# A change to a kernel

A Trainium2 kernel in raw Bass. Each change is traced through the code before it is run; then its result is given, and at the end why.

## The inputs

From the reference program:

~~~python
D_MODEL = 1024
BATCH = 1
SEQ = 256
DEPTH = 1
CHUNK = 64
CONV_A_GROUPS = 8
CONV_A_GROUP_DIM = D_MODEL // 16
CONV_A_DIM = CONV_A_GROUPS * CONV_A_GROUP_DIM
CONV_A_WIDTH = 3
DN_HEADS = 4
DN_HEAD_DIM = D_MODEL // 8
DN_DIM = DN_HEADS * DN_HEAD_DIM
DN_CONV_WIDTH = 4
MIX_DIM = CONV_A_DIM + DN_DIM
IN_PROJ_DIM = 3 * CONV_A_DIM + 4 * DN_DIM + 2 * DN_HEADS
N_GROUPS = 4
EXPERTS_PER_GROUP = 8
N_EXPERTS = N_GROUPS * EXPERTS_PER_GROUP
TOP_K = 2
EXPERT_FF = D_MODEL // 2
MOE_BLOCK = 128
EPS = 1e-6
DEPTH_2 = 2
N_EVEN = (DEPTH_2 + 1) // 2
N_ODD = DEPTH_2 // 2
RET_HEADS = 4
RET_DV = D_MODEL // 2 // RET_HEADS
RET_DK = RET_DV
ROPE_BASE = 10000.0
GLA_HEADS = 4
GLA_DV = D_MODEL // 2 // GLA_HEADS
GLA_DK = GLA_DV // 2
GLA_RANK = 16
GLA_TAU = 16.0
AB_IN = sum(AB_SIZES)
HGRN_DK = 128
HGRN_HEADS = D_MODEL // HGRN_DK
HGRN_DV = D_MODEL // HGRN_HEADS
C_IN = 4 * D_MODEL
D_FF = ((8 * D_MODEL // 3 + 255) // 256) * 256
N_EXPERTS_2 = 8
_drawn_inputs = setup_inputs
def setup_inputs(seed=0):
    out = dict(first_inputs(seed))
    for name, value in second_inputs(seed + 1).items():
        if name != "x":
            out[name + "_2"] = value
    return out
def setup_inputs(seed=0):
    import zlib
    import numpy as np
    out = dict(_drawn_inputs(seed))
    spreads = {}
    factors = {'norm_mix_g_2': 2.91,
     'norm_ffn_g_2': 9.13,
     'final_norm_g_2': 8.076,
     'gla_b_a2_2': 4.074,
     'ret_norm_g_2': 22.853,
     'gla_norm_g_2': 8.0,
     'hgrn_lb_logits_2': 8.0,
     'hgrn_norm_g_2': 30.417}
    for name, (base, spread) in spreads.items():
        noise = np.random.default_rng([zlib.crc32(name.encode()), seed]).standard_normal(out[name].shape)
        drawn = base * np.exp(spread * noise) if base else spread * noise
        out[name] = __import__('jax').numpy.asarray(drawn.astype(out[name].dtype))
    for name, factor in factors.items():
        out[name] = (out[name] * factor).astype(out[name].dtype)
    return out
~~~

## The kernel

This version passes the check below. Parts that the changes do not touch are left out, as marked.

~~~python
from contextlib import ExitStack
import concourse.bass as bass
from concourse import mybir
import numpy as np
F32 = mybir.dt.float32
F32R = mybir.dt.float32r
I32 = mybir.dt.int32
ALU = mybir.AluOpType
ACT = mybir.ActivationFunctionType
AX_X = mybir.AxisListType.X
EXP_LN = "natural_log_exp_and_others"
P = 128
T = 256
# ... lines 14 to 34 left out
C_EYE, C_GROUP, C_CAUSAL, C_BEFORE, C_IOTA, C_ROT = (n * P for n in range(6))
# ... lines 36 to 74 left out
        both = p // (2 * s) == f // (2 * s)
# ... lines 76 to 90 left out
def is_large(i):
    return isinstance(i, int) and 0 <= i < LOOP_FROM and ITEMS[i][1] == 96
# ... lines 93 to 105 left out
def program(nc, known, A):
    found = {}
    ctx = ExitStack()
    with ctx:
# ... lines 110 to 132 left out
        psum = ctx.enter_context(nc.psum_tensor("psum", [P, 8, 512], F32))
        eye = consts[:, C_EYE:C_EYE + P]
        group_ones = consts[:, C_GROUP:C_GROUP + P]
        causal = consts[:, C_CAUSAL:C_CAUSAL + P]
        before = consts[:, C_BEFORE:C_BEFORE + P]
# ... lines 138 to 151 left out
        def bank(b, n=1):
            return psum[:, b:b + n, :].rearrange("p b c -> p (b c)")
# ... lines 154 to 175 left out
        S = {s: steps(f"{s}_scalar") for s in stages}
# ... lines 177 to 179 left out
        for m in ("moe1", "moe2"):
            moe_sems[m] = {w: sem(f"{m}_{w}") for w in (
                "gate_done", "up_done", "silu_done", "hidden_done", "hiddenT_done", "hiddenT_kept",
                "down_done", "y_kept", "shareT_done", "shareT_kept", "spread_done", "spread_added",
# ... lines 184 to 253 left out
        def _(sp):
# ... lines 255 to 291 left out
            def one(e):
                return slice(e, e + 1) if isinstance(e, int) else bass.ds(e, 1)
# ... lines 294 to 342 left out
            def positions():
                sp.wait_ge(moe_sems["moe1"]["spread_added"], trips1 * 8 + 5)
                sp.dma_start(a_pos, A["positions"]).then_inc(loaded_positions, 16)
            send_part("two", TWO, after_moe1, positions)
            def moe2_load(e, at):
                what, b, n = LOADS2[at]
                c0, Q = BLOCKS2[b]
                e = slice(e, e + 1) if isinstance(e, int) else bass.ds(e, 1)
# ... lines 351 to 422 left out
        def normed(dve, st, after=lambda r: None):
# ... lines 424 to 439 left out
        def tokens_hi(act, st):
            for r in range(4):
                act.wait_ge(*V[st].at(f"h{r}"))
                nc.scalar.activation(quarter(tok[0], r), quarter(hT, r), ACT.Copy).then_inc(*S[st].step())
# ... lines 444 to 469 left out
        def weights_hi_of(act, st, part, name, quarters, before=None):
# ... lines 471 to 473 left out
            for q in quarters:
# ... lines 475 to 477 left out
                nc.scalar.activation(w_hi[:, :, c], w[:, :, c], ACT.Copy).then_inc(*S[st].step())
# ... lines 479 to 630 left out
        def mixer1_tensor(pe):
# ... lines 632 to 680 left out
            for h in range(H4):
                for t in range(NT):
                    mm = nc.tensor.matmul(inst(bank(4, 2), h, t), bv[:, h, t:t + 1].to_broadcast([P, P]), eye,
# ... lines 684 to 707 left out
            def by_rows(name, x, b0):
                for h in range(H4):
                    for t in range(NT):
                        mm = nc.tensor.transpose(inst(bank(b0, 2), h, t), inst(x, h, t), eye)
# ... lines 712 to 801 left out
        def mixer1_scalar(act):
# ... lines 803 to 823 left out
            def keep(name, out, func=ACT.Copy, parts=range(2)):
# ... lines 825 to 878 left out
            nc.scalar.activation(m1_X, bank(4, 2), ACT.Copy).then_inc(*s.step())
            s.name("X0")
            for n in range(1, len(LEVELS)):
                for half in range(2):
# ... lines 883 to 887 left out
                    nc.scalar.activation(m1_U[:, half * 512:(half + 1) * 512], bank(4 + half), ACT.Copy)\
# ... lines 889 to 893 left out
            nc.scalar.activation(m1_wT, bank(0, 2), ACT.Copy).then_inc(*s.step())
# ... lines 895 to 921 left out
        def mixer1_vector(dve):
# ... lines 923 to 1035 left out
            nc.vector.scalar_tensor_tensor(blocks(m1_Y), blocks(m1_Y), -1.0, spread(eye), ALU.mult, ALU.add)\
# ... lines 1037 to 1125 left out
        x_pick, x_share, x_shareT = (carve(r_base + 256 * n, 256) for n in range(3))
# ... lines 1127 to 1162 left out
        def route_quarter(pe, m, r):
# ... lines 1164 to 1184 left out
            for t in range(NT):
                for k in (2 * r, 2 * r + 1):
                    mm = nc.tensor.transpose(bank(4 + 2 * t + r // 2)[:, k % 4 * P:(k % 4 + 1) * P],
                                             hT[:, k, t * P:(t + 1) * P], eye)
# ... lines 1189 to 1206 left out
        def route_scalar(act, m, waits):
# ... lines 1208 to 1218 left out
            for half in range(2):
                for t in range(NT):
# ... lines 1221 to 1223 left out
                    if m.groups:
                        nc.scalar.activation(row.rearrange("p (k b c) -> p k b c", k=KC, b=KC)[:, :, 4 * half:4 * half + 4, :],
                                             bank(4 + 2 * t + half).rearrange("p (b c k) -> p k b c", b=4, k=KC),
                                             ACT.Copy, scale=by_token_).then_inc(*s.step())
                    else:
                        nc.scalar.activation(row[:, half * 512:half * 512 + 512], bank(4 + 2 * t + half),
                                             ACT.Copy, scale=by_token_).then_inc(*s.step())
# ... lines 1231 to 1322 left out
                for t in range(NT):
                    do(nc.vector.scalar_tensor_tensor(m.by_pass(m.slot)[:, t], numbers.unsqueeze(2).to_broadcast([P, m.passes, n]),
                                                      -float(m.slots), g2[:, t, :].unsqueeze(1).to_broadcast([P, m.passes, n]),
                                                      ALU.mult, ALU.add))
                do(nc.vector.reduce_max(w[:, 534:535], tokens_of, AX_X))
                over = w[:, 560:560 + m.passes - 1]
                do(nc.vector.scalar_tensor_tensor(over, numbers[:, 1:], float(m.slots),
                                                  w[:, 534:535].to_broadcast([P, m.passes - 1]), ALU.mult, ALU.is_lt))
            else:
                square = [P, n, n]
                key, rank, count, inner = (w[:, 700 + 8 * x:708 + 8 * x] for x in range(4))
                onehot, part = (w[:, 740 + n * n * x:740 + n * n * (x + 1)].rearrange("p (j e) -> p j e", j=n)
                                for x in range(2))
                def per_item(out, per_expert):
                    do(nc.vector.tensor_tensor(part, onehot, per_expert.unsqueeze(1).to_broadcast(square), ALU.mult))
                    do(nc.vector.reduce_sum(out, part, AX_X))
                do(nc.vector.scalar_tensor_tensor(key, tokens_of, 8.0, consts[:, C_KEY:C_KEY + n],
                                                  ALU.mult, ALU.add))
                do(nc.vector.tensor_tensor(part, key.unsqueeze(1).to_broadcast(square),
                                           key.unsqueeze(2).to_broadcast(square), ALU.is_gt))
                do(nc.vector.reduce_sum(rank, part, AX_X))
                do(nc.vector.tensor_tensor(onehot, consts[:, C_RANK:C_RANK + n].unsqueeze(2).to_broadcast(square),
                                           rank.unsqueeze(1).to_broadcast(square), ALU.is_equal))
                per_item(inner, consts[:, C_IOTA:C_IOTA + n])
                do(nc.vector.tensor_copy(expert_of[0:1, :], inner[0:1, :]))
                do(nc.vector.tensor_copy(key, tokens_of))
                per_item(count, key)
                base = consts[:, C_BASE:C_BASE + m.passes * n].rearrange("p (s j) -> p s j", s=m.passes)
                for t in range(NT):
                    per_item(inner, g2[:, t, :])
                    do(nc.vector.tensor_tensor(m.by_pass(m.slot)[:, t], inner.unsqueeze(1).to_broadcast([P, m.passes, n]),
                                               base, ALU.subtract))
                    per_item(inner, gt[:, t, :])
                    do(nc.vector.tensor_copy(m.by_pass(m.gate)[:, t], inner.unsqueeze(1).to_broadcast([P, m.passes, n])))
                more = [P, m.passes - 1, n]
                beyond = w[:, 870:870 + (m.passes - 1) * n].rearrange("p (s j) -> p s j", s=m.passes - 1)
                do(nc.vector.tensor_tensor(beyond, count.unsqueeze(1).to_broadcast(more), base[:, 1:, :], ALU.is_gt))
                over = w[:, 560:560 + m.passes - 1]
                do(nc.vector.reduce_max(over, beyond, AX_X))
            do(nc.vector.reduce_sum(w[:, 540:541], over, AX_X))
            nc.vector.tensor_scalar(m.cell, w[0:1, 540:541], 1.0, float(m.iters), ALU.add, ALU.mult)\
                .then_inc(*v.step())
            v.name("trips")
            dve.wait_ge(*v.last())
            if g:
                gate_values()
                every = [P, NT, m.passes, n]
                do(nc.vector.tensor_copy(m.by_pass(m.gate), gt.unsqueeze(2).to_broadcast(every)))
        PC = 2 * C1
        q_Xg, q_hidT = x_Xg[:, 0:KC * PC], x_hidT[:, 0:4 * PC]
        q_silu, q_hid, q_y, q_shareT = (a[0:PC, :] for a in (x_silu, x_hid, x_y, x_shareT))
        def pick_block(a, t, x, stride=PC):
            return a[:, t * stride + x * C1:t * stride + (x + 1) * C1]
        def moe_tensor(pe, m):
            sem_, per, C = m.sem, m.per, m.slots
            s, v = S[m.st], V[m.st]
            def gather(i):
                pe.wait_ge(sem_["pick_ready"], i + 2)
                pe.wait_ge(sem_["gathered_kept"], i + 1)
                for k in range(KC):
                    for t in range(NT):
                        mm = nc.tensor.matmul(bank(7)[:, k * PC:(k + 1) * PC],
                                              r_hrow[:, t * D + k * P:t * D + (k + 1) * P],
                                              x_pick[:, t * PC:(t + 1) * PC], start=(t == 0), stop=(t == NT - 1))
                mm.then_inc(sem_["gathered"], 1)
            def gate_up(j, p):
                i = j * 2 + p
                pe.wait_ge(sem_["gathered_kept"], i + 2)
                pe.wait_ge(sem_["hidden_done"], i + 1)
                w = [at.rearrange("p (k n) -> p k n", n=FF1) for at in gate_at + up_at[p]]
                for half in range(2):
                    for x in range(2):
                        pe.wait_ge(gate_landed[x][half], 16 * (i + 1))
                        pe.wait_ge(up_landed[p][x][half], 16 * (j + 1))
                    for k in range(4 * half, 4 * half + 4):
                        for s in range(4):
                            x = s % 2
                            mm = nc.tensor.matmul(bank(0)[s * C:(s + 1) * C, :],
                                                  q_Xg[:, k * PC + x * C:k * PC + (x + 1) * C], w[s][:, k, :],
                                                  start=(k == 0), stop=(k == KC - 1))
# ... lines 1403 to 1415 stand in the diff
                    for j in range(2):
                        k = 2 * r + j
                        mm = nc.tensor.matmul(bank(5 - r % 2)[:, j * T:(j + 1) * T], q_y[:, k * P:(k + 1) * P],
                                              q_shareT, start=True, stop=True)
                    mm.then_inc(sem_["spread_done"], 1)
            def down(j, p):
                i = j * 2 + p
                pe.wait_ge(sem_["hidden_done"], i + 2)
                pe.wait_ge(sem_["hiddenT_kept"], i + 1)
                for f in range(4):
                    mm = nc.tensor.transpose(bank(6)[:, f * P:(f + 1) * P], x_hid[:, f * P:(f + 1) * P], eye)
                mm.then_inc(sem_["hiddenT_done"], 1)
                w = [at.rearrange("p (f n) -> p f n", n=D) for at in (down_at[p], down_at[2])]
                pe.wait_ge(down_landed[p], 16 * (j + 1))
                pe.wait_ge(down_landed[2], 16 * (i + 1))
                pe.wait_ge(sem_["y_kept"], i + 1)
                pe.wait_ge(sem_["hiddenT_kept"], i + 2)
                for f in range(4):
                    for half in range(2):
                        for x in range(per):
                            at = half * PC + x * C
                            mm = nc.tensor.matmul(bank(2)[at:at + C, :], q_hidT[:, f * PC + x * C:f * PC + (x + 1) * C],
                                                  w[x][:, f, half * 512:(half + 1) * 512],
                                                  start=(f == 0), stop=(f == 3))
                mm.then_inc(sem_["down_done"], 1)
            for w, first in (("up_done", 3), ("shareT_done", 2), ("spread_done", 5), ("gathered", 1),
                             ("hiddenT_done", 1), ("down_done", 1)):
                pe.sem_inc(sem_[w], first)
            pe.wait_ge(*s.at("hrow"))
            gather(0)
            pe.wait_ge(*v.at("trips"))
            n = m.trip_count(pe)
# ... lines 1448 to 1464 stand in the diff
            v = V[m.st]
            def silu(i):
                act.wait_ge(sem_["up_done"], i * 2 + 5)
                act.wait_ge(sem_["hidden_done"], i + 1)
                nc.scalar.activation(q_silu.rearrange("p (f c) -> p f c", f=4),
                                     bank(0)[0:PC, :].rearrange("p (c f) -> p f c", f=4), ACT.Silu)\
                    .then_inc(sem_["silu_done"], 1)
# ... lines 1472 to 1478 stand in the diff
            def keep_hidden(i):
                act.wait_ge(sem_["hiddenT_done"], i + 2)
                act.wait_ge(sem_["down_done"], i + 1)
                nc.scalar.activation(q_hidT.rearrange("p (f c) -> p f c", f=4),
                                     bank(6).rearrange("p (f c) -> p f c", f=4)[:, :, 0:PC], ACT.Copy)\
                    .then_inc(sem_["hiddenT_kept"], 1)
            def keep_y(i):
                act.wait_ge(sem_["down_done"], i + 2)
                act.wait_ge(sem_["spread_done"], i * 4 + 5)
# ... lines 1488 to 1511 stand in the diff
            def pick(i):
                for t in range(NT):
                    for x in range(per):
                        at = i * per + (per + x)
                        col = slice(at, at + 1) if isinstance(at, int) else bass.ds(at, 1)
                        ins = nc.vector.tensor_scalar(pick_block(x_pick, t, x), consts[:, C_IOTA:C_IOTA + C],
                                                      m.slot[:, t, col], None, ALU.is_equal)
                ins.then_inc(sem_["pick_ready"], 1)
            def share(i):
                for t in range(NT):
                    for x in range(per):
                        at = i * per + x
                        col = slice(at, at + 1) if isinstance(at, int) else bass.ds(at, 1)
                        ins = nc.vector.tensor_scalar(pick_block(x_share, t, x, P), consts[:, C_IOTA:C_IOTA + C],
                                                      m.slot[:, t, col], m.gate[:, t, col], ALU.is_equal, ALU.mult)
                ins.then_inc(sem_["share_ready"], 1)
            def hidden(i):
                dve.wait_ge(sem_["silu_done"], i + 2)
                dve.wait_ge(sem_["hiddenT_done"], i + 1)
                nc.vector.tensor_tensor(q_hid.rearrange("p (f c) -> p f c", f=4),
                                        q_silu.rearrange("p (f c) -> p f c", f=4),
                                        bank(0)[PC:2 * PC, :].rearrange("p (c f) -> p f c", f=4), ALU.mult)\
                    .then_inc(sem_["hidden_done"], 1)
            def add_spread(i, after=lambda r: None):
                for r in range(4):
                    dve.wait_ge(sem_["spread_done"], i * 4 + r + 2)
                    x = xT[:, 2 * r:2 * r + 2, :]
                    nc.vector.tensor_tensor(x, x, bank(5 - r % 2).rearrange("p (b t) -> p b t", t=T), ALU.add)\
                        .then_inc(sem_["spread_added"], 1)
                    after(r)
            for w, first in (("share_ready", 2), ("hidden_done", 1), ("spread_added", 5)):
                dve.sem_inc(sem_[w], first)
            nc.vector.memset(x_share, 0.0)
            nc.vector.memset(x_hid, 0.0).then_inc(sem_["start"], 1)
# ... lines 1546 to 1567 stand in the diff
            nc.vector.memset(weights[:, :, 0:4], 1.0).then_inc(*V["mix2"].step())
            nc.vector.tensor_tensor(weights[:, :, 4:8], param("final_g", 8).unsqueeze(2).to_broadcast([P, KC, 4]),
                                    param("final_g", 8).unsqueeze(2).to_broadcast([P, KC, 4]), ALU.mult)\
                .then_inc(*V["mix2"].step())
            V["mix2"].name("n_weights")
            dve.wait_ge(*V["mix2"].last())
            dve.wait_ge(sem_["spread_added"], n * 4 + 1)
            add_spread(n, lambda r: with_gain(dve, "mix2", n_gain, r, (sem_["spread_added"], n * 4 + r + 2)))
        MAIN, MORE = 64, 32
        TOGETHER = {0: (1, 2, 3), 3: (4, 5, 6)}
        WIDE = 256
        z_Xg = carve(o_Xg, KC * WIDE)
        z_picks = carve_r(0, NT * WIDE)
        z_pick_one = carve_r(8032, 256)
        z_hrow = (hT_r[0][:, :], carve_r(2400, NT * D))
        z_y = (carve_r(1024, D), carve_r(o_y, D))
        z_sel = carve_r(8032 + 512, T)
        z_gate, z_gate_upper, z_gate_more = (carve(2304 + n, 1) for n in range(3))
        z_silu, z_hid, z_hidT_0 = (carve(hi_at + 2 * CHUNK + 1536 * n, 1536) for n in range(3))
        z_hidT = [[z_hidT_0[:, 512 * j:512 * (j + 1)] for j in range(3)],
                  [carve(at, BLOCKS2[1][1]) for at in (512, 6496, 8944)]]
        def slots_of(i):
            return C2 if is_large(i) else MAIN
        def groups_next(i):
            return isinstance(i, int) and i in TOGETHER
        def group_of(i):
            return [n for n, items in enumerate(TOGETHER.values()) if i in items] if isinstance(i, int) else []
        def at_in_group(i):
            for items in TOGETHER.values():
                if isinstance(i, int) and i in items:
                    return sum(slots_of(n) for n in items if n < i)
            return 0
        def gathered_at(i, part):
            if group_of(i):
                return 8 + 4 * group_of(i)[0] + part
            return 6 + part if isinstance(i, int) else i * 2 + (2 + part)
        def all_gathered(i):
            return gathered_at(i, 3 if group_of(i) else 1)
        def has_previous(i):
            return not isinstance(i, int) or i > 0
        def moe2_items(eng, body):
            body(0)
            eng.wait_ge(*V[M2.st].at("trips"))
            n = M2.trip_count(eng)
            for i in range(1, LOOP_FROM):
                body(i)
            with nc.Fori(LOOP_FROM, n, engines=[eng.engine], hint_back_edge=True) as i:
                body(i)
            return n
        def gather_bank(i):
            return 3 if isinstance(i, int) else 0
        def column(i):
            return slice(i, i + 1) if isinstance(i, int) else bass.ds(i, 1)
        def by_row(ap, Q):
            return ap.rearrange("p (f c) -> p c f", c=Q // P)
        def by_chunk(ap, Q):
            return ap.rearrange("p (c f) -> p c f", c=Q // P)
        def y_parts(i, half):
            upper = slice(half * MAIN, (half + 1) * MAIN)
            yield ((slice(0, MAIN), slice(half * 512, (half + 1) * 512)), bank(6)[upper, :],
                   (z_gate, z_gate_upper)[half][upper, :])
            if is_large(i):
                for q in (2 * half, 2 * half + 1):
                    rows_ = slice(q * MORE, (q + 1) * MORE)
                    yield ((slice(MAIN, C2), slice(q * 256, (q + 1) * 256)), bank(7)[rows_, 0:256],
                           z_gate_more[rows_, :])
        def moe2_tensor(pe):
            m = M2
            sem_ = m.sem
            e, s, v = E[m.st], S[m.st], V[m.st]
            def gather_first():
                pe.wait_ge(sem_["pick_ready"], 6)
                for r in range(2):
                    for k in range(4 * r, 4 * r + 4):
                        for t in range(NT):
                            mm = nc.tensor.matmul(bank(gather_bank(0) + r)[:, (k % 4) * C2:(k % 4 + 1) * C2],
                                                  r_hrow[:, t * D + k * P:t * D + (k + 1) * P],
                                                  x_pick[:, t * C2:(t + 1) * C2], start=(t == 0), stop=(t == NT - 1))
                    mm.then_inc(sem_["gathered"], 1)
            def gather_one(i):
# ... lines 1648 to 1692 left out
            def share_transposed(i):
                pe.wait_ge(sem_["share_ready"], i + 2)
                for t in range(NT):
                    mm = nc.tensor.transpose(bank(5)[:, t * P:(t + 1) * P], x_share[:, t * P:(t + 1) * P], eye)
                mm.then_inc(sem_["shareT_done"], 1)
            def spread_back(i, following=lambda r: None, looped=False):
                pe.wait_ge(sem_["shareT_kept"], i + 2)
                K = C2 if looped or is_large(i - 1) else MAIN
                for r in range(4):
                    if r % 2 == 0:
                        pe.wait_ge(y_lo_kept, i * 2 + r // 2)
                    if r >= 2:
                        pe.wait_ge(sem_["spread_added"], i * 4 + r)
# ... lines 1706 to 1713 left out
            def hidden_transposed(i, b):
# ... lines 1715 to 1717 left out
                for j in range(3 if is_large(i) else 2):
                    for c in range(Q // P):
                        mm = nc.tensor.transpose(bank(b0 + j)[:, c * P:(c + 1) * P],
                                                 z_hid[:, j * 512 + c * P:j * 512 + (c + 1) * P], eye)
# ... lines 1722 to 1750 left out
            def item(i):
                pe.wait_ge(sem_["silu_done"], i * 2 + 1)
                if not isinstance(i, int):
# ... lines 1754 to 1756 left out
                if has_previous(i):
                    spread_back(i, looped=not isinstance(i, int))
                gate_or_up(i, "g", 0, range(4, 8))
                pe.wait_ge(sem_["spread_added"], i * 4 + 5)
# ... lines 1761 to 1763 left out
                if isinstance(i, int) and i == 0:
# ... lines 1765 to 1768 left out
                share_transposed(i + 1)
                down(i, 0, (0, 1))
                pe.wait_ge(sem_["shareT_kept"], i + 3)
# ... lines 1772 to 1781 left out
            for w, first in (("shareT_done", 2), ("spread_done", 5), ("gathered", 5), ("hiddenT_done", 1)):
# ... lines 1783 to 1793 left out
        def moe2_scalar(act):
# ... lines 1795 to 1805 left out
            def keep_gathered(i):
                C = slots_of(i)
                for r in range(2):
                    act.wait_ge(sem_["gathered"], gathered_at(i, r))
                    kept = z_Xg[:, 4 * r * WIDE:4 * (r + 1) * WIDE].rearrange("p (k c) -> p k c", k=4)[:, :, 0:C]
                    out = bank(gather_bank(i) + r)[:, 0:4 * C2].rearrange("p (k c) -> p k c", k=4)[:, :, 0:C]
                    nc.scalar.activation(kept, out, ACT.Copy).then_inc(sem_["gathered_kept"], 1)
            def keep_group(i):
                for r in range(4):
                    act.wait_ge(sem_["gathered"], gathered_at(TOGETHER[i][0], r))
                    nc.scalar.activation(z_Xg[:, 2 * r * WIDE:2 * (r + 1) * WIDE], bank(3 + r % 3), ACT.Copy)\
                        .then_inc(sem_["gathered_kept"], 1)
            def keep_hidden(i, b):
# ... lines 1819 to 1821 left out
                for j in range(3 if is_large(i) else 2):
                    ins = nc.scalar.activation(z_hidT[b][j][:, 0:Q], bank(b0 + j)[:, 0:Q], ACT.Copy)
                ins.then_inc(sem_["hiddenT_kept"], 1)
            def keep_y(i):
                act.wait_ge(moe2_used, (i + 1) * len(LOADS2))
                act.wait_ge(sem_["spread_done"], i * 4 + 5)
                act.wait_ge(sem_["shareT_kept"], i + 3)
                for half in range(2):
                    for to, from_, by in y_parts(i, half):
                        ins = nc.scalar.activation(z_y[0][to], from_, ACT.Copy, scale=by)
                    ins.then_inc(sem_["y_kept"], 1)
            def item(i):
                if not isinstance(i, int):
                    keep_gathered(i)
# ... lines 1836 to 1844 left out
            keep_gathered(0)
            nc.scalar.activation(z_hrow[0], r_hrow, ACT.Copy).then_inc(*S[m.st].step())
# ... lines 1847 to 1855 left out
        def moe2_vector(dve):
# ... lines 1857 to 1874 left out
            def share(i):
                C = slots_of(i - 1)
                dve.wait_ge(sem_["shareT_done"], i + 1)
                if not isinstance(i, int):
                    for t in range(NT):
                        nc.vector.memset(x_share[:, t * P + MAIN:t * P + C2], 0.0)
                for t in range(NT):
                    ins = nc.vector.tensor_scalar(x_share[:, t * P:t * P + C], consts[:, C_IOTA:C_IOTA + C],
                                                  m.slot[:, t, column(i)], m.gate[:, t, column(i)],
                                                  ALU.is_equal, ALU.mult)
                ins.then_inc(sem_["share_ready"], 1)
            def hidden(i, b):
                Q = BLOCKS2[b][1]
                dve.wait_ge(sem_["silu_done"], i * 2 + b + 2)
                dve.wait_ge(*gate_up_used(i, "u", b))
                dve.wait_ge(sem_["hiddenT_done"], i * 2 + b + 1)
                for j in range(3 if is_large(i) else 2):
                    at = slice(j * 512, j * 512 + Q)
                    ins = nc.vector.tensor_tensor(by_chunk(z_hid[:, at], Q), by_chunk(z_silu[:, at], Q),
                                                  by_row(bank(3 + j)[:, 0:Q], Q), ALU.mult)
                ins.then_inc(sem_["hidden_done"], 1)
            def add_spread(i, after=lambda r: None):
                for r in range(4):
                    dve.wait_ge(sem_["spread_done"], i * 4 + r + 2)
                    x = xT[:, 2 * r:2 * r + 2, :]
                    nc.vector.tensor_tensor(x, x, bank(3 + r % 2).rearrange("p (b t) -> p b t", t=T), ALU.add)\
                        .then_inc(sem_["spread_added"], 1)
                    after(r)
            def keep_share(i):
                dve.wait_ge(sem_["shareT_done"], i + 2)
                nc.vector.reduce_sum(z_gate, bank(5)[:, 0:T], AX_X).then_inc(share_summed, 1)
                nc.vector.tensor_scalar(z_sel, bank(5)[:, 0:T], 0.0, None, ALU.is_gt)
                dve.wait_ge(share_summed, i)
                for q in range(4):
                    nc.vector.tensor_copy(z_gate_more[q * MORE:(q + 1) * MORE, :], z_gate[MAIN:C2, :])
                nc.vector.tensor_copy(z_gate_upper[MAIN:2 * MAIN, :], z_gate[0:MAIN, :])\
                    .then_inc(sem_["shareT_kept"], 1)
            def keep_y(i):
                dve.wait_ge(sem_["shareT_kept"], i + 3)
# ... lines 1914 to 1919 left out
            def item(i):
                if groups_next(i):
                    pick_group(i)
                if not isinstance(i, int):
                    dve.wait_ge(sem_["gathered"], all_gathered(i))
                if not isinstance(i, int) or i + 1 == LOOP_FROM:
# ... lines 1926 to 1928 left out
                hidden(i, 0)
                share(i + 1)
                keep_share(i + 1)
                hidden(i, 1)
                keep_y(i)
            for w, first in (("share_ready", 2), ("hidden_done", 1), ("spread_added", 5), ("shareT_kept", 2)):
                dve.sem_inc(sem_[w], first)
            dve.sem_inc(y_lo_kept, 1)
            nc.vector.memset(x_share, 0.0).then_inc(sem_["start"], 1)
            dve.wait_ge(sem_["start"], 1)
            n = moe2_items(dve, item)
            dve.wait_ge(sem_["spread_added"], n * 4 + 1)
            add_spread(n, lambda r: with_gain(dve, "final", param("final2_g", 8), r,
                                              (sem_["spread_added"], n * 4 + r + 2)))
# ... lines 1943 to 2022 left out
        def gated_scalar_rows(act, x):
            s = S[x.st]
            for b in range(x.N // 512):
                act.wait_ge(*E[x.st].at(f"{x.tag}kr{b}"))
                for half in range(2):
                    nc.scalar.activation(c_kd[half][:, b * 512:(b + 1) * 512], bank(bank_of("kr") + b), ACT.Copy,
# ... lines 2029 to 2088 left out
        def take_scores(dve, x, n):
# ... lines 2090 to 2092 left out
            if n == 0:
                nc.vector.tensor_tensor(blocks(c_AT), blocks(bank(b0, 2)), spread(eye), ALU.mult).then_inc(*v.step())
# ... lines 2095 to 2102 left out
        def k_rows(pe, x, k, b0=4):
            e = E[x.st]
            for b in range(x.N // 512):
                for j in range(4):
                    mm = nc.tensor.transpose(bank(b0 + b)[:, j * P:(j + 1) * P],
                                             k[:, b * 512 + j * P:b * 512 + (j + 1) * P], eye)
# ... lines 2109 to 2202 left out
        def keep_banks(act, st, name, names, base, out, func=ACT.Copy, scale=1.0, parts=range(2)):
# ... lines 2204 to 2220 left out
        def mixer2_tensor(pe):
# ... lines 2222 to 2235 left out
            for n, (steps_of, name, cols_) in enumerate(((V, "n_both", n_second), (S, "n_first", n_first))):
                pe.wait_ge(*steps_of[st].at(name))
                for t in range(NT):
                    mm = nc.tensor.matmul(bank(5 - n)[:, t * P:(t + 1) * P],
                                          cols_[:, 8 * t:8 * t + 1].to_broadcast([P, P]), eye,
# ... lines 2241 to 2299 left out
        def mixer2_scalar(act, waits):
# ... lines 2301 to 2340 left out
            for half, (name, out, scale) in enumerate((("bqk_0", b_q, 64 ** -0.5), ("bqk_1", b_k, 1.0))):
                round_next(act, st, "two", PROJ2, "bqk", half)
                act.wait_ge(*e.at(name))
                nc.scalar.activation(out, bank(2 * (B2 % 2) + half), ACT.Copy, scale=scale).then_inc(*s.step())
                s.name(name)
                if half == 0:
                    act.wait_ge(*e.at("low"))
                    nc.scalar.activation(b_low[0:16, :], bank(6)[0:16, 0:T], ACT.Copy).then_inc(*s.step())
# ... lines 2349 to 2373 left out
            for b in range(2):
                act.wait_ge(*e.at(f"akr{b}"))
                for half in range(2):
                    for h in (2 * b, 2 * b + 1):
                        nc.scalar.activation(c_kd[half][:, h * T:(h + 1) * T],
                                             bank(4 + b)[:, (h % 2) * T:(h % 2 + 1) * T], ACT.Copy,
# ... lines 2380 to 2567 left out
        def ffn_scalar(act):
            st = "ffn"
            e, s, v = E[st], S[st], V[st]
            def split(n):
# ... lines 2572 to 2575 left out
                nc.scalar.activation(hi, src, ACT.Copy).then_inc(*s.step())
                s.name(f"w_hi{n}")
            def hidden_hi(c):
# ... lines 2579 to 2581 left out
                nc.scalar.activation(f_hid_hi[c % 2], f_hid[c % 2], ACT.Copy).then_inc(*s.step())
# ... lines 2583 to 2847 left out
        def _(act):
# ... lines 2849 to 2851 left out
            mixer2_scalar(act, [(moe_sems["moe1"]["spread_added"], n * 4 + x) for x in range(2, 6)])
# ... lines 2853 to 2856 left out
            final_scalar(act, [(moe_sems["moe2"]["spread_added"], n * 4 + x) for x in range(2, 6)])
# ... lines 2858 to 2915 left out
    core = {"target_bir_lowering": False, "num_devices": 1, "dynamic_dma_scratch_size": 1024}
# ... lines 2917 to 2922 left out
~~~

## The check

Each version is built for the chip and then run in the instruction-level simulator with its race detector on. The run must end, and the outputs must be finite and agree with the reference within bounds. A version can fail by a data race, a semaphore race, a deadlock, NaN or inf, wrong values, a read of memory that it has not written, or a refusal by the build. The simulator fills memory that was never written with NaN and refuses most reads of bytes that still belong to an earlier tile.

## Change 1, to the kernel above

~~~diff
--- before.py
+++ after.py
@@ -1403,13 +1403,14 @@
                     mm.then_inc(sem_["up_done"], 1)
             def share_transposed(i):
                 pe.wait_ge(sem_["share_ready"], i + 2)
-                pe.wait_ge(sem_["spread_added"], i * 4 + 1)
+                pe.wait_ge(sem_["shareT_kept"], i + 1)
                 for t in range(NT):
-                    mm = nc.tensor.transpose(bank(4)[:, t * P:(t + 1) * P], x_share[:, t * P:(t + 1) * P], eye)
+                    mm = nc.tensor.transpose(bank(3)[:, t * P:(t + 1) * P], x_share[:, t * P:(t + 1) * P], eye)
                 mm.then_inc(sem_["shareT_done"], 1)
             def spread_back(i):
                 pe.wait_ge(sem_["y_kept"], i + 1)
                 pe.wait_ge(sem_["shareT_kept"], i + 2)
+                pe.wait_ge(sem_["spread_added"], i * 4 + 1)
                 for r in range(4):
                     if r >= 2:
                         pe.wait_ge(sem_["spread_added"], i * 4 + r)
@@ -1448,17 +1449,17 @@
             pe.wait_ge(sem_["start"], 1)
             def pair(j, p):
                 if not isinstance(j, int) or p:
-                    share_transposed(j * 2 + p)
+                    gather(j * 2 + p)
+                gate_up(j, p)
+                if not isinstance(j, int) or p:
                     spread_back(j * 2 + p)
-                gate_up(j, p)
-                gather(j * 2 + (p + 1))
+                share_transposed(j * 2 + (p + 1))
                 down(j, p)
             for p in range(2):
                 pair(0, p)
             with nc.Fori(1, n, engines=[pe.engine], hint_back_edge=True) as j:
                 for p in range(2):
                     pair(j, p)
-            share_transposed(n * 2)
             spread_back(n * 2)
         def moe_scalar(act, m):
             sem_ = m.sem
@@ -1472,7 +1473,7 @@
             def keep_share(i):
                 act.wait_ge(sem_["shareT_done"], i + 2)
                 act.wait_ge(sem_["spread_done"], i * 4 + 1)
-                nc.scalar.activation(q_shareT, bank(4)[0:PC, 0:T], ACT.Copy).then_inc(sem_["shareT_kept"], 1)
+                nc.scalar.activation(q_shareT, bank(3)[0:PC, 0:T], ACT.Copy).then_inc(sem_["shareT_kept"], 1)
             def keep_gathered(i):
                 act.wait_ge(sem_["gathered"], i + 2)
                 nc.scalar.activation(q_Xg, bank(7), ACT.Copy).then_inc(sem_["gathered_kept"], 1)
@@ -1488,24 +1489,21 @@
                 nc.scalar.activation(q_y[:, 0:512], bank(2)[0:PC, :], ACT.Copy)
                 nc.scalar.activation(q_y[:, 512:1024], bank(2)[PC:2 * PC, :], ACT.Copy).then_inc(sem_["y_kept"], 1)
             def pair(i):
+                keep_gathered(i)
                 silu(i)
+                keep_share(i + 1)
                 keep_hidden(i)
-                keep_gathered(i + 1)
                 keep_y(i)
             for w, first in (("silu_done", 1), ("shareT_kept", 2), ("gathered_kept", 1), ("hiddenT_kept", 1),
                              ("y_kept", 1)):
                 act.sem_inc(sem_[w], first)
             act.wait_ge(*v.at("trips"))
             n = m.trip_count(act)
-            keep_gathered(0)
-            pair(0)
-            keep_share(1)
-            pair(1)
+            for p in range(2):
+                pair(p)
             with nc.Fori(1, n, engines=[act.engine], hint_back_edge=True) as j:
                 for p in range(2):
-                    keep_share(j * 2 + p)
                     pair(j * 2 + p)
-            keep_share(n * 2)
             return n * 2
         def moe_vector(dve, m):
             sem_, per, C = m.sem, m.per, m.slots
@@ -1546,22 +1544,19 @@
             dve.wait_ge(sem_["start"], 1)
             n = m.trip_count(dve)
             def pair(i):
-                if not isinstance(i, int) or i:
-                    dve.wait_ge(sem_["shareT_done"], i + 1)
-                    share(i)
                 dve.wait_ge(sem_["gathered"], i + 2)
                 pick(i + 1)
+                dve.wait_ge(sem_["shareT_done"], i + 2)
+                share(i + 1)
+                hidden(i)
                 if not isinstance(i, int) or i:
                     add_spread(i)
-                hidden(i)
             for p in range(2):
                 pair(p)
             with nc.Fori(1, n, engines=[dve.engine], hint_back_edge=True) as j:
                 for p in range(2):
                     pair(j * 2 + p)
             n = n * 2
-            dve.wait_ge(sem_["shareT_done"], n + 1)
-            share(n)
             nc.vector.tensor_tensor(n_gain[:, 0:KC], param("final_g", 8), param("mix2_g", 8), ALU.mult)\
                 .then_inc(*V["mix2"].step())
             weights = n_weights[:, 0:64].rearrange("p (k n) -> p k n", n=8)
~~~

### Trace

1. Hunks in order.
   - `share_transposed`: target moves from bank 4 to bank 3; its wait on `spread_added` becomes `shareT_kept >= i + 1`.
   - `spread_back`: gains `spread_added >= i * 4 + 1`.
   - PE `pair(i)`: now gather(i), gate_up(i), spread_back(i), share_transposed(i+1), down(i). The closing share_transposed and the look-ahead gather go.
   - `keep_share`: reads bank 3.
   - ACT `pair(i)`: now keep_gathered(i), silu(i), keep_share(i+1), keep_hidden(i), keep_y(i). The outer keep_gathered(0) and keep_share calls go.
   - DVE `pair(i)`: now pick(i+1), share(i+1), hidden(i), add_spread(i). The closing `share(n)` and its wait go.

2. Presets: `up_done` 3, `shareT_done` 2, `spread_done` 5, `gathered`, `hiddenT_done`, `down_done` 1; `silu_done` 1, `shareT_kept` 2, `gathered_kept`, `hiddenT_kept`, `y_kept` 1; `share_ready` 2, `hidden_done` 1, `spread_added` 5.

3. Trip i=0.
   - PE: gather(0) before the loop gives `gathered` 2. Its `pick_ready >= 2` comes from left-out lines and is unchanged.
   - DVE: sees `gathered >= 2`, runs pick(1). `shareT_done >= 2` is met by the preset; share(1) gives `share_ready` 3.
   - ACT: keep_gathered(0) gives `gathered_kept` 2.
   - PE: gate_up(0) needs `gathered_kept` 2 and `hidden_done` 1; two increments take `up_done` to 5.
   - ACT: silu(0) needs 5 and gives `silu_done` 2. DVE: hidden(0) gives `hidden_done` 2.
   - PE: share_transposed(1) needs `share_ready` 3 and `shareT_kept` 2, both present; `shareT_done` 3.
   - ACT: keep_share(1) needs 3 and `spread_done` 5; `shareT_kept` 3.
   - PE: down(0) needs `hidden_done` 2; `hiddenT_done` 2. ACT keep_hidden(0) gives `hiddenT_kept` 2; the matmuls give `down_done` 2; keep_y(0) gives `y_kept` 2.
   ACT has keep_share before keep_hidden, and PE has share_transposed before down, so those orders match.

4. Trip i=1.
   - PE: gather(1) needs `pick_ready` 3 and `gathered_kept` 2, so bank 7 has been read; `gathered` 3.
   - ACT: keep_gathered(1) follows keep_y(0), already free to run; `gathered_kept` 3. gate_up(1) takes `up_done` to 7.
   - PE: spread_back(1) needs `y_kept` 2, `shareT_kept` 3, `spread_added` 5; all hold. r=0 and r=1 fill banks 5 and 4; r=2 needs `spread_added` 6.
   Can PE stall here against DVE, which now has hidden(1) before add_spread(1)? hidden(1) needs `silu_done` 3 and `hiddenT_done` 2. silu(1) needs only `up_done` 7 and `hidden_done` 2. Those come from work PE issued before spread_back(1), so DVE reaches add_spread, and r=2 and r=3 proceed. `spread_done` ends at 9, `spread_added` at 9.
   - DVE's share(2) needs `shareT_done` 3, given in trip 0. share_transposed(2) needs `share_ready` 4 and `shareT_kept` 3. keep_share(2) needs `shareT_done` 4 and `spread_done` 9. keep_y(1) also needs 9.

5. General loop trip i. Every PE wait names work from an earlier PE instruction or the preceding pair: gather(i) on pick(i) from DVE pair i-1, gate_up(i) on keep_gathered(i), spread_back(i) on keep_y(i-1) and keep_share(i). DVE's first wait, `gathered >= i + 2`, is gather(i), which opens PE's pair i. No cycle forms from printed waits.

6. Last trip and tail, with n passes, N = 2n. pick(N) needs `gathered >= N + 1`: preset 1 plus gathers 0..N-1 gives N+1. Final spread_back(N): `y_kept` is 1+N, wanted N+1; `shareT_kept` is 2+N, wanted N+2; `spread_added` is 5+4(N-1) = 4N+1, wanted 4N+1. DVE's `spread_added >= n * 4 + 1` (n already doubled) holds, and add_spread(N) ends at 4N+5, matching SP's `trips1 * 8 + 5`.

7. Bank 3. Within moe_tensor the others are banks 0, 2, 4, 5, 6, 7, so bank 3 has only the PE transposes and ACT's keep_share. Second transpose against the first read: `shareT_kept >= i + 1` closes it. Earlier users in routing: PE waited on ACT's `hrow`, DVE's `trips`, and share(1), later on DVE's queue. The precise routing banks are left out. Afterwards PE has waited for `shareT_kept` N+2 before it can start the next phase.

8. Banks 4 and 5. The removed wait `spread_added >= i * 4 + 1` reappears in `spread_back` before r=0, so every previous add has left both banks. r=2 and r=3 keep their own waits. PE and DVE therefore do not meet in a bank.

9. Buffer lifetimes.
   - `x_share`: rewritten by share(i+1) after `shareT_done >= i + 2`, that is transpose(i) done.
   - `q_shareT`: rewritten by keep_share(i+1) after `spread_done >= (i+1)*4+1`, all four steps of spread_back(i).
   - `q_y`: keep_y(i) waits `spread_done >= i * 4 + 5`, the same point, so spread_back's later place is covered.
   - `q_Xg`: keep_gathered(i) overwrites what gate_up(i-1) read. silu(i-1), earlier on ACT, waited for `up_done` 2(i-1)+5, both halves.
   - `x_pick`: pick(i+1) follows `gathered >= i + 2`.

10. share(1) now reads `m.gate` and writes `x_share` sooner. Is the gate copy or the memset still in flight? Both precede `memset(x_hid, 0.0).then_inc(sem_["start"], 1)` on DVE, and DVE waits `start >= 1`. The Trainium skill calls VectorE's queue strict FIFO and describes a drain after each op, while warning that the drain alone is no visibility fence. Here a semaphore on a later op is awaited, and one intervening op is also stated to remove that hazard.

11. Removed tail. The old wait `shareT_done >= n + 1` before `n_gain` is matched by pair N-1's `shareT_done >= i + 2`, the same number. `pick(N)` now has no consumer, and its write is ordered before share(N), which PE awaits. `gathered` and `gathered_kept` finish one lower than before. A left-out waiter on that last count would stall; none is printed for this block.

12. Values: share(i+1) uses columns `(i+1)*per`, item i's under pick's offset of `per`, and spread_back(i+1) pairs it with keep_y(i)'s output. Items 0..N-1 are each added once. The transpose keeps shape and dtype, and `bank(3)[0:PC, 0:T]` is a legal ACT read.

13. Nothing printed fails. The riskiest new access is spread_back's r=1 write to bank 4, now without the transpose's wait ahead of it; `pe.wait_ge(sem_["spread_added"], i * 4 + 1)` closes it. Remaining doubt lies in unseen SP waits and routing's bank use. The forecast is a pass.

Verdict before the run: it passes the check (chance of passing: 86 in 100).

### Result

The version passed the check. It also gave the right result on a Trainium2 chip.

## Why change 1 passed

A near version failed with a data race:

~~~text
PsumBankConflict: PSUM bank conflict (core 0): PE WRITE(psum) and the earlier DVE READ(psum) both use PSUM bank 5, partitions 0-31, and nothing orders them: the earlier instruction is DVE instruction #247 and engine PE is only synchronized with DVE instructions through #246.
Prior Instruction I-14429 : DVE TensorTensor wait:S[moe1_spread_done]>=8 out=[dt.float32@xT_set+1024:[[2048, 128], [1, 512]]] in=[dt.float32@xT_set+1024:[[2048, 128], [1, 512]], dt.float32@psum_set+2560:[[4096, 128], [1, 512]]] op=AluOpType.add  update:S[moe1_spread_added]++1
[cut]
~~~

From that version to this one:

~~~diff
--- before.py
+++ after.py
@@ -1411,4 +1411,5 @@
                 pe.wait_ge(sem_["y_kept"], i + 1)
                 pe.wait_ge(sem_["shareT_kept"], i + 2)
+                pe.wait_ge(sem_["spread_added"], i * 4 + 1)
                 for r in range(4):
                     if r >= 2:
~~~

It could most easily have broken where PE refills banks 5 and 4 for r=0 and r=1. Before the change, `share_transposed(i)` waited `spread_added >= i * 4 + 1` directly before `spread_back(i)`. The transpose now goes to bank 3 without that wait, and DVE runs `share(i + 1)` and `hidden(i)` before `add_spread(i)`, so PE's waits on pick, share and hidden reach no add of that pair. Of the older waits inside `spread_back`, only those of r=2 and r=3 count adds; the one of r=3 covers the first two.

The line added to `spread_back` restores the order. For i=2 it asks 9: preset 5 plus the four adds of `add_spread(1)`.

The near version lacks exactly that line. Its message names a DVE add waiting `moe1_spread_done >= 8`, which is i=1, r=2 (4+2+2), reading bank 5. PE was synchronised only through #246, likely the r=1 add that r=3's wait for 7 covers. The PE write is not printed; likely it is `spread_back(2)`, r=0.

The rule is in the message (same bank, same partitions, unordered) and in the Trainium skill's PSUM page: TensorE writing and VectorE reading one bank and quadrant at once collide, and the hardware does not arbitrate. The near version on a chip: not run.

The trace in hindsight. The forecast was right. Step 8 decided it, with the line step 13 quotes; step 13 names r=1 in bank 4, the near run failed in bank 5, and the same line guards both.

Step 5 is false: "Every PE wait names work from an earlier PE instruction or the preceding pair". `gate_up(i)` needs `keep_gathered(i)`, `down(i)` needs `hidden(i)`, and r=2 and r=3 need adds of `add_spread(i)`, all of the same pair. No cycle follows.

Step 7 is false in "The precise routing banks are left out": `route_quarter` prints `bank(4 + 2 * t + r // 2)`, banks 4 to 7; other routing lines are left out.

Steps 3, 7 and 11 lean on left-out lines. The pass settles, for the simulator, the doubt about unseen waiters and routing's banks.

To carry over. When a change moves a matmul or transpose off a PSUM bank, list the waits that stood before it and check which later writes to the old banks relied on them, counting whether the remaining waits reach the last VectorE read of each bank.
